# A change to a kernel

A Trainium2 kernel in Tile. Each change is traced through the code before it is run; then its result is given, and at the end why.

## The inputs

From the reference program:

~~~python
D_MODEL = 1024
BATCH = 1
SEQ = 1024
DEPTH = 2
CHUNK = 64
N_A_LAYERS = max(1, DEPTH // 2)
N_B_LAYERS = DEPTH - N_A_LAYERS
A_HEADS = 16
A_HEAD_DIM = D_MODEL // A_HEADS
A_LEFT_CHUNKS = 8
A_BAND = (A_LEFT_CHUNKS + 1) * CHUNK
A_MAX_REL = 2 * CHUNK
B_HEADS = 16
B_NOPE_DIM = 64
B_ROPE_DIM = 32
B_V_DIM = 64
B_Q_LORA = 384
B_KV_LORA = 256
ROPE_THETA = 10000.0
Q_BLOCK = 128
FFN_DIM = 2816
CONV_WIDTH = 3
NORM_EPS = 1e-6
NEG_INF = -1e30
kernel_name = "yoco_chunkrel_mla_convffn_adaln"
_drawn_inputs = setup_inputs
def setup_inputs(seed: int = 0) -> dict:
    key = jax.random.key(seed)
    ks = iter(jax.random.split(key, 40))
    D = D_MODEL
    def nrm(shape, scale):
        return jax.random.normal(next(ks), shape, jnp.float32) * scale
    def gain(shape):
        return 1.0 + nrm(shape, 0.02)
    x = nrm((BATCH, SEQ, D), 1.0)
    c = nrm((BATCH, D), 1.0)
    positions = (jnp.arange(SEQ, dtype=jnp.int32)[None, :]
                 + jax.random.randint(next(ks), (BATCH, 1), 0, 4096, dtype=jnp.int32))
    return {
        "x": x,
        "c": c,
        "positions": positions,
        "mod_w": nrm((DEPTH, D, 6 * D), 0.5 * D ** -0.5),
        "mod_b": nrm((DEPTH, 6 * D), 0.02),
        "norm1_g": gain((DEPTH, D)),
        "norm2_g": gain((DEPTH, D)),
        "a_wqkv": nrm((N_A_LAYERS, D, 3 * A_HEADS * A_HEAD_DIM), D ** -0.5),
        "a_wo": nrm((N_A_LAYERS, A_HEADS * A_HEAD_DIM, D), (A_HEADS * A_HEAD_DIM) ** -0.5),
        "a_rel_bias": nrm((N_A_LAYERS, A_HEADS, 2 * A_MAX_REL + 1), 0.5),
        "kv_mod_w": nrm((D, 2 * D), 0.5 * D ** -0.5),
        "kv_mod_b": nrm((2 * D,), 0.02),
        "kv_norm_g": gain((D,)),
        "b_wdkv": nrm((D, B_KV_LORA), D ** -0.5),
        "b_kv_lat_norm_g": gain((B_KV_LORA,)),
        "b_wuk": nrm((B_KV_LORA, B_HEADS * B_NOPE_DIM), B_KV_LORA ** -0.5),
        "b_wuv": nrm((B_KV_LORA, B_HEADS * B_V_DIM), B_KV_LORA ** -0.5),
        "b_wkr": nrm((D, B_ROPE_DIM), D ** -0.5),
        "b_wdq": nrm((N_B_LAYERS, D, B_Q_LORA), D ** -0.5),
        "b_q_norm_g": gain((N_B_LAYERS, B_Q_LORA)),
        "b_wuq": nrm((N_B_LAYERS, B_Q_LORA, B_HEADS * B_NOPE_DIM), B_Q_LORA ** -0.5),
        "b_wqr": nrm((N_B_LAYERS, B_Q_LORA, B_HEADS * B_ROPE_DIM), B_Q_LORA ** -0.5),
        "b_wo": nrm((N_B_LAYERS, B_HEADS * B_V_DIM, D), (B_HEADS * B_V_DIM) ** -0.5),
        "f_win": nrm((DEPTH, D, 2 * FFN_DIM), D ** -0.5),
        "f_conv_w": nrm((DEPTH, CONV_WIDTH, 2 * FFN_DIM), CONV_WIDTH ** -0.5),
        "f_conv_b": nrm((DEPTH, 2 * FFN_DIM), 0.02),
        "f_wout": nrm((DEPTH, FFN_DIM, D), FFN_DIM ** -0.5),
        "final_g": gain((D,)),
    }
def setup_inputs(seed=0):
    import zlib
    import numpy as np
    out = dict(_drawn_inputs(seed))
    spreads = {}
    factors = {'norm1_g': 8.0,
     'norm2_g': 6.308,
     'a_rel_bias': 3.32,
     'kv_mod_b': 8.0,
     'kv_norm_g': 8.0,
     'b_kv_lat_norm_g': 34.917,
     'b_wkr': 3.607,
     'b_q_norm_g': 8.0,
     'b_wqr': 3.593,
     'f_conv_b': 6.956,
     'final_g': 9.873}
    for name, (base, spread) in spreads.items():
        noise = np.random.default_rng([zlib.crc32(name.encode()), seed]).standard_normal(out[name].shape)
        drawn = base * np.exp(spread * noise) if base else spread * noise
        out[name] = __import__('jax').numpy.asarray(drawn.astype(out[name].dtype))
    for name, factor in factors.items():
        out[name] = (out[name] * factor).astype(out[name].dtype)
    return out
~~~

## The kernel

This version passes the check below. Parts that the changes do not touch are left out, as marked.

~~~python
import math
from contextlib import ExitStack
import numpy as np
import concourse.bass as bass
import concourse.tile as tile
from concourse import mybir
from concourse.masks import make_identity
from concourse._compat import with_exitstack
F32 = mybir.dt.float32
F32R = mybir.dt.float32r
I32 = mybir.dt.int32
AF = mybir.ActivationFunctionType
ALU = mybir.AluOpType
PSUM = bass.MemoryType.PSUM
DRAM = bass.MemoryType.DRAM
P = 128
D = 1024
S = 1024
KT = D // P
HF = 512
NF = 22
EPS = 1e-6
NEG = -1e30
SH1, SC1, G1, SH2, SC2, G2 = range(6)
LEAD = 12
class Fill:
    def __init__(self):
        self.q, self.credit = [], 0.0
    def add(self, gens, due=0):
        self.q += [(g, due) for g in gens]
    def step(self):
        while self.q:
            try:
                next(self.q[0][0])
                return True
            except StopIteration:
                self.q.pop(0)
        return False
    def pull(self, n):
        self.credit += n
        while self.credit >= 1:
            self.credit -= 1
            if not self.step():
                self.credit = 0.0
    def until(self, u):
        while any(d <= u for _, d in self.q):
            if not self.step():
                break
            self.credit -= 1
# ... lines 50 to 57 left out
):
    nc = tc.nc
    V, A, G, T = nc.vector, nc.scalar, nc.gpsimd, nc.tensor
    load = nc.sync.dma_start
    ctx.enter_context(tc.manual_schedule(engines={mybir.EngineType.PE}))
    def pool(name, bufs=1, **kw):
        return tc.tile_pool(name=name, bufs=bufs, reuse_waits="tile", **kw)
    def halves(hf):
        return slice(hf * HF, (hf + 1) * HF)
    cp = ctx.enter_context(pool("cp"))
    hp_ = ctx.enter_context(pool("hnp"))
    dp = ctx.enter_context(tc.tile_pool(name="dp", bufs=1, space=DRAM))
    h0_d = dp.tile([KT, P, S], F32, name="h0_d")
    o_d = [dp.tile([2, KT, P, S], F32, name=f"o_d{l}") for l in range(2)]
    ident = cp.tile([P, P], F32, name="ident")
    make_identity(nc, ident)
    ones = cp.tile([P, P], F32, name="ones")
    G.memset(ones, 1.0)
    def vec(name, src, shape):
        t = cp.tile(shape, F32, name=name)
        load(t, src)
        return t
# ... lines 80 to 82 left out
    cact = cp.tile([P, KT], F32, name="cact")
    A.activation(cact, c_in, AF.Tanh, scale=0.5)
    V.scalar_tensor_tensor(cact, cact, 1.0, c_in, op0=ALU.add, op1=ALU.mult)
    V.tensor_scalar(cact, cact, 0.5, None, op0=ALU.mult)
    mods = cp.tile([P, 112], F32, name="mods")
    def mod(l, j):
        return mods[:, l * 48 + j * 8 : l * 48 + j * 8 + 8]
    def matvec(mp, stage, srcs, per, tag, nacc):
        acc = mp.tile([P, 512], F32, tag=tag, name="macc", bufs=nacc)
        for i, src in enumerate(srcs):
            t = mp.tile([P, per, 512], F32, tag=tag + "w", name="mw", bufs=stage)
            load(t, src)
            for j in range(per):
                kt = i * per + j
                if kt == 0:
                    V.tensor_scalar(acc, t[:, j], cact[:, 0:1], None, op0=ALU.mult)
                else:
                    V.scalar_tensor_tensor(acc, t[:, j], cact[:, kt : kt + 1], acc, op0=ALU.mult, op1=ALU.add)
        return acc
    def columns(ps, acc):
        for i in range(4):
            T.matmul(ps[:, i : i + 1], acc[:, i * P : (i + 1) * P], ones[:, 0:1], start=True, stop=True)
    def mod_rest(mp, psf, ch, nacc=1):
        acc = matvec(mp, 4 - nacc, [mod_r[ch, :, k : k + 1, :] for k in range(KT)], 1, "mr", nacc)
        def finish():
            ps = psf()
            columns(ps, acc)
            m0 = 16 + 4 * ch
            V.tensor_tensor(mods[:, m0 : m0 + 4], ps[:, 0:4], mb[:, m0 : m0 + 4], op=ALU.add)
        return finish
    def gain(name, g, sc):
        t = cp.tile([P, KT], F32, name=name)
        V.scalar_tensor_tensor(t, sc, 1.0, g, op0=ALU.add, op1=ALU.mult)
        return t
    def move(dst, src):
        load(dst.bitcast(F32), src.bitcast(F32))
    def loader(st_pool, w_pool, width, nst, nw, tag="w"):
        def go(src, n):
            st = st_pool.tile([P, width], F32, tag="wst", name="wst", bufs=nst)
            load(st[:, :n], src)
            h = w_pool.tile([P, width], F32R, tag=tag + "H", name="wH", bufs=nw)
            lo = w_pool.tile([P, width], F32R, tag=tag + "L", name="wL", bufs=nw)
            A.copy(h[:, :n], st[:, :n])
            G.tensor_tensor(lo[:, :n], st[:, :n], h[:, :n].bitcast(F32), op=ALU.subtract)
            return h, lo
        return go
    def gemm_k(ps, w, aH, aL, k, nk):
        for i, (lhs, rhs) in enumerate(((w[0], aH), (w[0], aL), (w[1], aH))):
            T.matmul(ps, lhs[:, k * P : (k + 1) * P], rhs(k), start=k == 0 and i == 0, stop=k == nk - 1 and i == 2)
    def gemm(ps, w, a, nk=KT, hook={}):
        for k in range(nk):
            gemm_k(ps, w, a[0], a[1], k, nk)
            if k in hook:
                hook[k]()
    def gemm_gen(psf, wf, a, nk, post):
        w = wf()
        ps = psf()
        for k in range(nk):
            gemm_k(ps, w, a[0], a[1], k, nk)
            if k == nk - 1:
                post(ps)
            yield
    def split(h, lo, src, eh, el):
        if eh is A:
            A.copy(h, src)
        else:
            eh.tensor_copy(h, src)
        el.tensor_tensor(lo, src, h.bitcast(F32), op=ALU.subtract)
    def tmp512(np_):
        return np_.tile([P, HF], F32, tag="nt", name="nt", bufs=4)
    def square_into(np_, acc, src, first):
        if first:
            A.activation(acc, src, AF.Square)
        else:
            sq = tmp512(np_)
            A.activation(sq, src, AF.Square)
            V.tensor_tensor(acc, acc, sq, op=ALU.add)
    def refine(r, v, t):
        V.tensor_tensor(t, r, r, op=ALU.mult)
        V.tensor_tensor(t, t, v, op=ALU.mult)
        V.tensor_scalar(t, t, -0.5, 1.5, op0=ALU.mult, op1=ALU.add)
        V.tensor_tensor(r, r, t, op=ALU.mult)
    def rstd_of(np_, psf, acc, dim):
        ps = psf()
        for n in range(4):
            T.matmul(ps[:, n : n + 1], acc[:, n * P : (n + 1) * P], ones[:, 0:1], start=True, stop=True)
        v, r, t = (np_.tile([P, 4], F32, tag=f"n4{z}", name="n4", bufs=1) for z in "vrt")
# ... lines 170 to 176 left out
        def spread():
            ps = psf()
            for n in range(4):
                ns = slice(n * P, (n + 1) * P)
                T.matmul(ps[:, ns], ones, dg[:, ns], start=True, stop=True)
            A.copy(acc, ps)
        return spread
    def rstd_col(pl, ss):
        V.tensor_scalar(ss, ss, 1.0 / D, EPS, op0=ALU.mult, op1=ALU.add)
        rs = pl.tile([P, 1], F32, tag="rs", name="rs", bufs=2)
        rt = pl.tile([P, 1], F32, tag="rt", name="rt", bufs=2)
        A.activation(rt, ss, AF.Sqrt)
        V.reciprocal(rs, rt)
        refine(rs, ss, rt)
        return rs
    def hn_tiles(hf):
        return (
            hp_.tile([P, KT, HF], F32R, tag=f"hnH{hf}", name=f"hnH{hf}"),
            hp_.tile([P, KT, HF], F32R, tag=f"hnL{hf}", name=f"hnL{hf}"),
        )
    def modulate(np_, h, hf, rstd, gv, sh):
        tH, tL = hn_tiles(hf)
        for k in range(KT):
            t1 = tmp512(np_)
            V.tensor_tensor(t1, h[hf][k], rstd, op=ALU.mult)
            t2 = tmp512(np_)
            A.activation(t2, t1, AF.Identity, bias=sh[:, k : k + 1], scale=gv[:, k : k + 1])
            split(tH[:, k], tL[:, k], t2, A if k % 4 else V, G if k % 4 else V)
        return tH, tL
    def act(hn_):
        return (lambda k: hn_[0][:, k, :], lambda k: hn_[1][:, k, :])
    def scores(ap, pss, npP, i, k0, score, in1, scale, cneg):
        n = P * (i + 1 - k0)
        sp = 1 if n <= HF else 2
        w = n // sp
        pt = ap.tile([P, n], F32, tag="p", name="p", bufs=npP)
        m = ap.tile([P, 2], F32, tag="m", name="m", bufs=4)
        for z in range(sp):
            s = pss.tile([P, HF], F32, tag="s", name="s")
            score(s[:, :w], i, k0 * P + z * w, w)
            V.tensor_tensor_reduce(
                out=pt[:, z * w : (z + 1) * w], in0=s[:, :w], in1=in1(n, z, sp, w),
                scale=1.0, scalar=-3e38, op0=ALU.add, op1=ALU.max, accum_out=m[:, z : z + 1],
            )
        nm = ap.tile([P, 1], F32, tag="nm", name="nm", bufs=4)
        if sp == 1:
            V.tensor_scalar(nm, m[:, 0:1], -scale, None, op0=ALU.mult)
        else:
            V.scalar_tensor_tensor(nm, m[:, 0:1], m[:, 1:2], cneg, op0=ALU.max, op1=ALU.mult)
        l = ap.tile([P, 1], F32, tag="l", name="l", bufs=4)
        A.activation(pt, pt, AF.Exp, bias=nm, scale=scale, accum_out=l)
        rl = ap.tile([P, 1], F32, tag="rl", name="rl", bufs=4)
        V.reciprocal(rl, l)
        G.tensor_scalar(pt, pt, rl, 1.0, op0=ALU.mult, op1=ALU.mult)
        return pt, k0
    def slot_groups(j, kt_lo):
        i0, i1 = 2 * j, 2 * j + 1
        both = list(range(kt_lo(i1), i0 + 1))
        single = [(k, 0) for k in range(kt_lo(i0), kt_lo(i1))] + [(i1, 1)]
        groups = [[(k, b) for k in both[g : g + 2] for b in range(2)] for g in range(0, len(both), 2)]
        if len(groups[-1]) == 2 and len(single) <= 2:
            groups[-1] += single
        else:
            groups.append(single)
        return groups
    def attention(units, ap, pss, pst, pso, npP, npT, kt_lo, env, scale, skew, fill, rate, before, begin, done, lead=0):
        cneg = ap.tile([P, 1], F32, tag="cneg", name="cneg")
        G.memset(cneg, -scale)
        pts, queue, pos = {}, [], {}
        def emit_s(u, b):
            if u < len(units):
                score, in1, _ = env(units[u])
                i = 2 * units[u][1] + b
                pts.setdefault(u, [None, None])[b] = scores(ap, pss, npP, i, kt_lo(i), score, in1, scale, cneg)
        def emit_t(u, gr):
            pT = pst.tile([P, HF], F32, tag="t", name="pT")
            for q, (k, b) in enumerate(gr):
                pt, k0 = pts[u][b]
                T.transpose(pT[:, q * P : (q + 1) * P], pt[:, (k - k0) * P : (k - k0 + 1) * P], ident)
            w = len(gr) * P
            tt = ap.tile([P, 2, HF], F32R, tag="pT", name="pTs", bufs=npT)
            A.copy(tt[:, 0, :w], pT[:, :w])
            V.tensor_tensor(tt[:, 1, :w], pT[:, :w], tt[:, 0, :w].bitcast(F32), op=ALU.subtract)
            return tt
        def emit_v(u, gr, tt, first, last):
            if first:
                pos[u] = pso.tile([P, HF], F32, tag="o", name="po")
            po = pos[u]
            vst = env(units[u])[2]
            mms, q = [], 0
            while q < len(gr):
                k, b = gr[q]
                nq = 2 if q + 1 < len(gr) and gr[q + 1][0] == k else 1
                mms += [(k, b, nq, q, z) for z in range(2)]
                q += nq
            for n, (k, b, nq, q, z) in enumerate(mms):
                T.matmul(
                    po[:, b * P : (b + nq) * P], vst(k), tt[:, z, q * P : (q + nq) * P],
                    start=first and n == 0, stop=last and n == len(mms) - 1, skip_group_check=True,
                )
            if last:
                tmp = ap.tile([P, 256], F32, tag="otmp", name="otmp", bufs=1)
                A.copy(tmp[0:64, :], po[64:128, 0:256])
                done(units[u], lambda dst: V.tensor_tensor(dst, po[0:64, 0:256], tmp[0:64, :], op=ALU.add))
                del pts[u]
        before(0)
        begin(0)
        fill.pull(lead)
        emit_s(0, 0)
        emit_s(0, 1)
        for u in range(len(units)):
            groups = slot_groups(units[u][1], kt_lo)
            r = rate(u)
            for gi, gr in enumerate(groups):
                if gi == 0:
                    if u + 1 < len(units):
                        fill.until(u + 1)
                        before(u + 1)
                    emit_s(u + 1, 0)
                if gi == min(1, len(groups) - 1):
                    emit_s(u + 1, 1)
                tt = emit_t(u, gr)
                fill.pull(r / 2)
                queue.append((u, gr, tt, gi == 0, gi == len(groups) - 1))
                if len(queue) > skew:
                    emit_v(*queue.pop(0))
                if gi == 0 and u:
                    begin(u)
                fill.pull(r / 2)
        while queue:
            emit_v(*queue.pop(0))
            fill.pull(1)
    def store_o(ap, l, pair, j, oF, rows):
        oh = ap.tile([P, 256], F32R, tag="oh", name="oh", bufs=1)
        ol = ap.tile([P, 256], F32R, tag="ol", name="ol", bufs=1)
        split(oh[rows], ol[rows], oF[rows], V, G)
        ts = slice(j * 256, (j + 1) * 256)
        move(o_d[l][0, pair, rows, ts], oh[rows])
        move(o_d[l][1, pair, rows, ts], ol[rows])
# ... lines 316 to 319 left out
    pp = pro.enter_context(pool("pro"))
    psp = pro.enter_context(pool("psp", space=PSUM))
    xts, pend_x = [], []
    for i in range(S // P):
        xt = pp.tile([P, D], F32, tag=f"xt{i}", name="xt")
        load(xt, x[i * P : (i + 1) * P, :])
        xts.append(xt)
    for xt in xts:
        sq = pp.tile([P, D], F32, tag="sq", name="sq", bufs=2)
        ss = pp.tile([P, 1], F32, tag="ss", name="ss", bufs=2)
        A.activation(sq, xt, AF.Square)
        s8 = pp.tile([P, 8], F32, tag="s8", name="s8", bufs=2)
        V.tensor_reduce(s8, sq.rearrange("p (a b) -> p a b", a=8), axis=mybir.AxisListType.X, op=ALU.add)
        V.tensor_reduce(ss, s8, axis=mybir.AxisListType.X, op=ALU.add)
        rs = rstd_col(pp, ss)
        V.tensor_scalar(xt, xt, rs, None, op0=ALU.mult)
    hn = [hn_tiles(hf) for hf in range(2)]
    accs = [psp.tile([P, HF], F32, tag=f"a{n}", name="acc") for n in range(6)]
    g1v = cp.tile([P, KT], F32, name="ga1")
    w0 = {}
    def pro_gemm(k):
        for n in range(6):
            which, hf = (1, 2, 0)[n // 2], n % 2
            a = act(hn[hf])
            gemm_k(accs[n], w0[which], a[0], a[1], k, KT)
    for q in range(4):
# ... lines 346 to 352 left out
        ps = psp.tile([P, HF], F32, tag="x", name="psm", bufs=2)
# ... lines 354 to 358 left out
        for k in (2 * q, 2 * q + 1):
            for hf in range(2):
                ps = psp.tile([P, 4, P], F32, tag="x", name="psx", bufs=2)
# ... lines 362 to 371 left out
    pi = pp.tile([P, P], I32, name="pi")
    load(pi, positions)
    rc = pp.tile([P, 1], F32, name="rc")
    load(rc, inv_freq)
    ang = pp.tile([P, P], F32, name="ang")
    V.tensor_copy(ang, pi)
    V.tensor_scalar(ang, ang, rc, None, op0=ALU.mult)
    nn = pp.tile([P, P], F32, name="nn")
    big = 1.5 * 2.0**23
    V.tensor_scalar(nn, ang, 1.0 / (2 * math.pi), None, op0=ALU.mult)
    V.tensor_scalar(nn, nn, big, None, op0=ALU.add)
# ... lines 383 to 389 left out
    hpi = pp.tile([P, 1], F32, name="hpi")
    G.memset(hpi, math.pi / 2)
    tr = pp.tile([P, 3, P], F32, name="tr")
# ... lines 393 to 396 left out
    trig_d = dp.tile([3, 16, S], F32, name="trig_d")
# ... lines 398 to 401 left out
    with ExitStack() as st:
# ... lines 403 to 405 left out
        psg = lambda: psA.tile([P, HF], F32, tag="g", name="pg", bufs=2)
        class Tagged:
            def __init__(self, tag, bufs):
                self.tag, self.bufs = tag, bufs
            def tile(self, shape, dt, tag, name):
                return psA.tile(shape, dt, tag=self.tag, name=name, bufs=self.bufs)
        pss, pst, pso = Tagged("s", 3), Tagged("t", 2), Tagged("o", 1)
        heads, biases, later = {}, {}, []
        def stack(ps, tiles):
            for e in range(2):
                t, t2 = tiles[e]
                r, o = slice(64 * e, 64 * e + 64), slice(64 - 64 * e, 128 - 64 * e)
                A.copy(t[r, :], ps[r, :])
                V.tensor_tensor(t[o, :], ps[r, :], t[r, :].bitcast(F32), op=ALU.subtract)
                if t2 is not None:
                    move(t2[r, :], t[o, :])
                    move(t2[o, :], t[r, :])
        def new_heads(pair):
            ka = [ap.tile([P, S], F32R, tag="KA", name="KA", bufs=4) for _ in range(2)]
            vst = ap.tile([P, KT, 2, P], F32R, tag="vst", name="vst", bufs=2)
            heads[pair] = ([[None, None], [None, None]], [[None, None], [None, None]], ka, vst)
        def take(pair, which, hf, ps):
            qa, qb, ka, vst = heads[pair]
            if which == 0:
                for e in range(2):
                    qa[e][hf] = ap.tile([P, HF], F32R, tag="QA", name="QA", bufs=6)
                    qb[e][hf] = ap.tile([P, HF], F32R, tag="QB", name="QB", bufs=6)
                stack(ps, [(qa[e][hf], qb[e][hf]) for e in range(2)])
            elif which == 1:
                stack(ps, [(ka[e][:, halves(hf)], None) for e in range(2)])
            else:
                vf = ap.tile([P, HF], F32, tag="vf", name="vf", bufs=2)
                A.copy(vf, ps)
                later.append((vf, vst, hf))
        def v_turn():
            while later:
                vf, vst, hf = later.pop(0)
                pT = pst.tile([P, 4, P], F32, tag="t", name="pvT")
                for q in range(4):
                    T.transpose(pT[:, q], vf[:, q * P : (q + 1) * P], ident)
                for e in range(2):
                    hi = vst[:, hf * 4 : hf * 4 + 4, e, 0:64]
                    A.copy(hi, pT[:, :, 64 * e : 64 * e + 64])
                    V.tensor_tensor(
                        vst[:, hf * 4 : hf * 4 + 4, e, 64:128], pT[:, :, 64 * e : 64 * e + 64], hi.bitcast(F32),
                        op=ALU.subtract,
                    )
        def pair_gens(pair):
            ws = {}
            def wf(which):
                if which not in ws:
                    ws[which] = load_w(wqkv[8 * which + pair], 1024)
                return ws[which]
            def one(which, hf):
                if which == 1 and hf == 0:
                    new_heads(pair)
                for i, _ in enumerate(
                    gemm_gen(psg, lambda: wf(which), act(hn[hf]), KT, lambda ps: take(pair, which, hf, ps))
                ):
                    if i == 3:
                        v_turn()
                    yield
            return [one(w, hf) for hf in range(2) for w in (1, 0, 2)]
        def kt_lo(i):
            return max(0, i - 4)
        def load_bias(pair):
            biases[pair] = []
            for e in range(2):
                bt = ap.tile([P, 640], F32, tag="bias", name="bias", bufs=2)
                load(bt, rel[2 * pair + e])
                G.tensor_scalar(bt, bt, 8.0, 1.0, op0=ALU.mult, op1=ALU.mult)
                G.memset(bt[64:128, 0:64], NEG)
                G.memset(bt[0:64, 576:640], NEG)
                biases[pair].append(bt)
        def env(unit):
            pair, j, e = unit
            qa, qb, ka, vst = heads[pair]
            bias = biases[pair][e]
            def score(dst, i, c0, w):
                hf, qi = divmod(i, 4)
                qs, ks = slice(qi * P, (qi + 1) * P), slice(c0, c0 + w)
                T.matmul(dst, qa[e][hf][:, qs], ka[e][:, ks], start=True, stop=False)
                T.matmul(dst, qb[e][hf][:, qs], ka[e][:, ks], start=False, stop=True)
            def in1(n, z, sp, w):
                return bias[:, 640 - n + z * w : 640 - n + (z + 1) * w]
            return score, in1, lambda k: vst[:, k, e, :]
        oFs, fill, mfin = {}, Fill(), []
        def before(u):
            pair, j, e = units[u]
            if j == 0 and e == 0:
                load_bias(pair)
            if u and j % 2 == 0 and e == 0:
                v_turn()
        def begin(u):
            pair, j, e = units[u]
            if j == 0 and e == 0:
                if pair < 7:
                    gens = pair_gens(pair + 1)
                    fill.add(gens[:3], 8 * pair + 8)
                    fill.add(gens[3:], 8 * pair + 12)
                if mfin:
                    mfin.pop()()
                mfin.append(mod_rest(mp, psg, pair))
        def done(unit, add):
            pair, j, e = unit
            if e == 0:
                oFs[j] = ap.tile([P, 256], F32, tag="oF", name="oF", bufs=2)
            add(oFs[j][64 * e : 64 * e + 64, :])
            if e == 1:
                store_o(ap, 0, pair, j, oFs[j], slice(0, P))
        new_heads(0)
        for n in (0, 4, 2, 1, 5, 3):
            take(0, (1, 2, 0)[n // 2], n % 2, accs[n])
        units = [(pair, j, e) for pair in range(8) for j in range(4) for e in range(2)]
        attention(units, ap, pss, pst, pso, 4, 5, kt_lo, env, 0.125, 2, fill, lambda u: 2.5, before, begin, done, LEAD)
        mfin.pop()()
    def new_h(pl):
        return [[pl.tile([P, HF], F32, tag=f"h{hf}_{m}", name=f"h{hf}_{m}") for m in range(KT)] for hf in range(2)]
    def mix_tail(hT, l, wo, init, np_):
        hn = [None, None]
        with ExitStack() as st:
            sp = st.enter_context(pool(f"wo{l}"))
            psw = st.enter_context(pool(f"psw{l}", space=PSUM))
            psg = lambda: psw.tile([P, HF], F32, tag="g", name="pwo", bufs=3)
            init(sp, psw)
            o = []
            for hf in range(2):
                tH, tL = hn_tiles(hf)
                for k in range(KT):
                    move(tH[:, k], o_d[l][0, k, :, halves(hf)])
                    move(tL[:, k], o_d[l][1, k, :, halves(hf)])
                o.append((tH, tL))
            gv = gain(f"gm{l}", ng[:, 2 + l], mod(l, SC2))
            acc = [np_.tile([P, HF], F32, tag=f"acc{hf}", name="acc") for hf in range(2)]
            lw = loader(wp, sp, 1024, 2, 5, "wo")
            ws = {}
            def norm(hf, psf):
                spread = rstd_of(np_, psf, acc[hf], D)
                def rest():
                    spread()
                    hn[hf] = modulate(np_, hT, hf, acc[hf], gv, mod(l, SH2))
                return rest
            order = [(m, hf) for b in (0, 4) for hf in range(2) for m in range(b, b + 4)]
            for n, (m, hf) in enumerate(order):
                if m not in ws:
                    ws[m] = lw(wo[m], 1024)
                ps = psg()
                gemm(ps, ws[m], act(o[hf]))
                V.scalar_tensor_tensor(hT[hf][m], ps, mod(l, G1)[:, m : m + 1], hT[hf][m], op0=ALU.mult, op1=ALU.add)
                square_into(np_, acc[hf], hT[hf][m], m == 0)
                if n == 12:
                    rest = norm(0, psg)
                if n == 13:
                    rest()
            return hn, lambda psf: norm(1, psf)
    def ffn(hT, l, hn, norm1, fp, psf, extra, tail):
        cw = fp.tile([P, 3, 44], F32, name="cw")
        load(cw, conv_w[:, l])
        cb = fp.tile([P, 44], F32, name="cb")
        load(cb, conv_b[:, l])
        psg = lambda: psf.tile([P, HF], F32, tag="g", name="pg", bufs=2)
# ... lines 567 to 589 left out
        def tile_gen(f, z, hf):
            if hf == 0:
                ws[f, z] = load_w(win[l, f, z], 1024)
                us[f, z] = psf.tile([P, 2, HF], F32, tag="s", name="pu", bufs=3)
                ys[f, z] = fp.tile([P, S], F32, tag=f"y{z}", name="y", bufs=1)
                if z == 1:
                    gs[f] = tuple(fp.tile([P, S], F32R, tag="g" + n, name="g" + n, bufs=3) for n in "HL")
# ... lines 597 to 607 left out
        def wout_tile(fs, m, hf):
            ms, ts = slice(m * P, (m + 1) * P), halves(hf)
            ps = psg()
            mms = [(wos[f][i], gs[f][j], ts) for f in fs for i, j in ((0, 0), (0, 1), (1, 0))]
            for i, (lhs, rhs, t) in enumerate(mms):
                T.matmul(ps, lhs[:, ms], rhs[:, t], start=i == 0, stop=i == len(mms) - 1)
            V.scalar_tensor_tensor(hT[hf][m], ps, mod(l, G2)[:, m : m + 1], hT[hf][m], op0=ALU.mult, op1=ALU.add)
# ... lines 615 to 617 left out
        for n, (f, z, hf) in enumerate(order):
# ... lines 619 to 638 left out
        for n, (fs, m, hf) in enumerate(wq):
# ... lines 640 to 642 left out
    qg = vec("qg", q_g, [P, 3])
    n_st = ctx.enter_context(ExitStack())
    hT = new_h(n_st.enter_context(pool("h0")))
    npool = n_st.enter_context(pool("norm0"))
    def init_x(sp, psw):
        for hf in range(2):
            xs = []
            for n in range(4):
                xt = sp.tile([P, D], F32, tag="xr", name="xr", bufs=4)
                load(xt, x[(4 * hf + n) * P : (4 * hf + n + 1) * P, :])
                xs.append(xt)
            for k in range(KT):
                ps = psw.tile([P, 4, P], F32, tag="x", name="psx", bufs=4)
                for n in range(4):
                    T.transpose(ps[:, n], xs[n][:, k * P : (k + 1) * P], ident)
                if k % 2:
                    V.tensor_copy(hT[hf][k], ps.rearrange("p a b -> p (a b)"))
                else:
                    A.copy(hT[hf][k], ps.rearrange("p a b -> p (a b)"))
    hn, norm1 = mix_tail(hT, 0, a_wo, init_x, npool)
    hkv = [None, None]
    acc = [npool.tile([P, HF], F32, tag=f"acc{hf}", name="acc") for hf in range(2)]
# ... lines 665 to 669 left out
        gkv, nxt = [], []
        def norm_kv(hf, psf):
            spread = rstd_of(npool, psf, acc[hf], D)
            def rest():
                spread()
                if not gkv:
                    gkv.append(gain("gkv", ng[:, 4], mods[:, 104:112]))
                hkv[hf] = modulate(npool, hT, hf, acc[hf], gkv[0], mods[:, 96:104])
            return rest
        def tail0(hf, m, n, psg):
            square_into(npool, acc[hf], hT[hf][m], m == 0)
            load(h0_d[m, :, halves(hf)], hT[hf][m])
            if n == 9:
                nxt.append(norm_kv(0, psg))
            if n == 11:
                nxt.pop()()
# ... lines 686 to 689 left out
    cos = bp.tile([P, S], F32, name="cos")
    sin = bp.tile([P, S], F32, name="sin")
# ... lines 692 to 695 left out
    ckH = bp.tile([P, 2, S], F32R, name="ckH")
    ckL = bp.tile([P, 2, S], F32R, name="ckL")
# ... lines 698 to 701 left out
    def rope(pl, src, hf, dH, dL):
        ts = halves(hf)
        raw = pl.tile([P, HF], F32, tag="rraw", name="rraw")
        A.copy(raw, src)
        sh = pl.tile([P, HF], F32, tag="rsh", name="rsh")
        V.stream_shuffle(sh, raw, mask=swap)
        V.tensor_tensor(raw, raw, cos[:, ts], op=ALU.mult)
        V.tensor_tensor(sh, sh, sin[:, ts], op=ALU.mult)
        V.tensor_tensor(raw, raw, sh, op=ALU.add)
        split(dH, dL, raw, V, G)
    vgrp = {}
    def v_gen(g, load_b, psg):
        vt = hp_.tile([P, KT, 4, P], F32R, tag="hnH0" if g % 2 == 0 else "hnL0", name="vt")
# ... lines 715 to 729 left out
    with ExitStack() as st:
        kp = st.enter_context(pool("kv"))
        psk = st.enter_context(pool("psk", space=PSUM))
        psg = lambda: psk.tile([P, HF], F32, tag="g", name="pg", bufs=4)
        psn = lambda: psk.tile([P, HF], F32, tag="n", name="pn", bufs=2)
        def latent(hn_, w, raw, la, first, hook):
            ps = psg()
            gemm(ps, w, act(hn_), KT, hook)
            A.activation(la if first else raw, ps, AF.Square)
            if not first:
                V.tensor_tensor(la, la, raw, op=ALU.add)
            V.tensor_copy(raw, ps)
        def finish(hf, raws, la, gv, dim, dst):
            spread = rstd_of(npool, psn, la, dim)
            def rest():
                spread()
                dH, dL = dst()
                ts = halves(hf)
                for m, raw in enumerate(raws):
                    V.tensor_tensor(raw, raw, la, op=ALU.mult)
                    A.activation(raw, raw, AF.Identity, scale=gv[:, m : m + 1])
                    split(dH[:, m, ts], dL[:, m, ts], raw, V, V)
            return rest
        stash = {}
        def first_of(name, fn):
            return lambda: stash.__setitem__(name, fn())
        def then(name, *more):
            def go():
                stash.pop(name)()
                for f in more:
                    f()
            return go
# ... lines 762 to 764 left out
        def ck_finish(hf):
            return lambda: finish(hf, *ckr[hf], latg, 256, lambda: (ckH, ckL))
        def hn1_make(hf):
            def go():
                hn1[hf] = modulate(npool, hT, hf, acc[hf], gb1, mod(1, SH1))
            return go
# ... lines 771 to 774 left out
        for hf in range(2):
            raws = [kp.tile([P, HF], F32, tag=f"ck{hf}{m}", name="ckraw") for m in range(2)]
            la = kp.tile([P, HF], F32, tag=f"la{hf}", name="la", bufs=1)
# ... lines 778 to 781 left out
            kr = kp.tile([P, HF], F32, tag=f"kr{hf}", name="kr")
# ... lines 783 to 788 left out
        def cq_tiles():
            if not cq:
                cq.append(hp_.tile([P, 4, S], F32R, tag="hnH1", name="cqH"))
                cq.append(hp_.tile([P, 4, S], F32R, tag="hnL1", name="cqL"))
            return cq
        qraw = []
        def cq_finish(hf):
            return lambda: finish(hf, *qraw[hf], qg, 384, cq_tiles)
# ... lines 797 to 800 left out
        for hf in range(2):
            raws = [kp.tile([P, HF], F32, tag=f"cq{hf}{m}", name="cqraw") for m in range(3)]
            la = kp.tile([P, HF], F32, tag=f"la{hf}", name="la", bufs=1)
# ... lines 804 to 808 left out
        def k_rope(hf):
            rope(kp, krr[hf], hf, cqH[:, 3, halves(hf)], cqL[:, 3, halves(hf)])
# ... lines 811 to 814 left out
        for n, _ in enumerate(vg0):
# ... lines 816 to 819 left out
        for _ in vg1:
# ... lines 821 to 823 left out
    wb = b_st.enter_context(pool("wb", side="right"))
    load_b = loader(wb, wb, 512, 2, 3)
    with ExitStack() as st:
        ap = st.enter_context(pool("attB"))
        psB = st.enter_context(pool("psB", space=PSUM))
        psg = lambda: psB.tile([P, HF], F32, tag="g", name="pg", bufs=2)
        class TaggedB:
            def __init__(self, tag, bufs):
                self.tag, self.bufs = tag, bufs
            def tile(self, shape, dt, tag, name):
                return psB.tile(shape, dt, tag=self.tag, name=name, bufs=self.bufs)
        pss, pst, pso = TaggedB("s", 3), TaggedB("t", 2), TaggedB("o", 1)
        mask = ap.tile([P, 576], F32, name="mask")
        G.memset(mask, 0.0)
        G.memset(mask[0:64, 512:576], NEG)
        qrs, heads = {}, {}
        def qr_gen(g):
            w = load_b(wqr[g], 384)
            qrs[g] = [None, None]
            for hf in range(2):
                ts = halves(hf)
                qh = ap.tile([P, HF], F32R, tag=f"qrH{hf}", name="qrH", bufs=1)
                ql = ap.tile([P, HF], F32R, tag=f"qrL{hf}", name="qrL", bufs=1)
                qrs[g][hf] = (qh, ql)
                yield from gemm_gen(
                    psg, lambda: w, (lambda k: cqH[:, k, ts], lambda k: cqL[:, k, ts]), 3,
                    lambda ps: rope(ap, ps, hf, qh, ql),
                )
        def head_gen(pair):
            hs = []
            for e in range(2):
                t = {n: ap.tile([P, S], F32R, tag="t" + n, name="t" + n, bufs=3) for n in ("qH", "qL", "kH", "kL")}
# ... lines 856 to 863 left out
            heads[pair] = hs
            def put(which, hf, ps):
                ts = halves(hf)
                for e in range(2):
                    t = heads[pair][e]
                    r = slice(64 * e, 64 * e + 64)
                    dH, dL = t[which + "H"], t[which + "L"]
                    A.copy(dH[0:64, ts], ps[r, :])
                    V.tensor_tensor(dL[0:64, ts], ps[r, :], dH[0:64, ts].bitcast(F32), op=ALU.subtract)
            for which, src, n, (cH, cL) in (("k", wuk, 2, (ckH, ckL)), ("q", wuq, 3, (cqH, cqL))):
                w = load_b(src[pair], n * P)
                for hf in range(2):
# ... lines 876 to 879 left out
                    )
        def env(unit):
            pair, j, e = unit
            vt, t = vgrp[pair // 2], heads[pair][e]
            def score(dst, i, c0, w):
                qs, ks = slice(i * P, (i + 1) * P), slice(c0, c0 + w)
                for n, (a, b) in enumerate((("qH", "kH"), ("qL", "kH"), ("qH", "kL"))):
                    T.matmul(dst, t[a][0:96, qs], t[b][0:96, ks], start=n == 0, stop=n == 2)
            def in1(n, z, sp, w):
                return mask[:, 576 - w : 576] if z == sp - 1 else mask[:, 0:w]
            return score, in1, lambda k: vt[:, k, 2 * (pair % 2) + e, :]
        fill = Fill()
        def before(u):
            pair, j, e = units[u]
            return
        def begin(u):
            pair, j, e = units[u]
            if j:
                return
            g = pair // 2
            if e == 0:
                if pair % 2 == 0 and 1 <= g + 1 < 4 and g:
                    fill.add([v_gen(g + 1, load_b, psg)], 8 * pair + 16)
                if pair % 2 == 1 and g + 1 < 4:
                    fill.add([qr_gen(g + 1)], 8 * pair + 4)
            elif pair < 7:
                fill.add([head_gen(pair + 1)], 8 * pair + 8)
        def done(unit, add):
            pair, j, e = unit
            oF = ap.tile([P, 256], F32, tag="oF", name="oF", bufs=2)
            rows = slice(64 * e, 64 * e + 64)
            add(oF[rows, :])
            store_o(ap, 1, pair, j, oF, rows)
        for gen in (qr_gen(0), head_gen(0)):
            for _ in gen:
                pass
        units = [(pair, j, e) for pair in range(8) for e in range(2) for j in range(4)]
        attention(units, ap, pss, pst, pso, 4, 4, lambda i: 0, env, 96.0**-0.5, 2, fill, lambda u: 1.1, before, begin, done)
    b_st.close()
    wp = ctx.enter_context(pool("wp2", side="right"))
    load_w = loader(wp, wp, 1024, 2, 3)
    n2 = ctx.enter_context(ExitStack())
    npool = n2.enter_context(pool("norm1"))
    hT = new_h(n2.enter_context(pool("h1")))
    def init_h(sp, psw):
        for hf in range(2):
            for m in range(KT):
                load(hT[hf][m], h0_d[m, :, halves(hf)])
    hn, norm1 = mix_tail(hT, 1, b_wo, init_h, npool)
    with ExitStack() as st:
        fp = st.enter_context(pool("ffn1"))
        psf = st.enter_context(pool("psf1", space=PSUM))
        fg = fp.tile([P, D], F32, name="fg")
        load(fg, final_g)
        def final(hf):
            for q in range(4):
                ps = psf.tile([P, 2, HF], F32, tag="s", name="pfin", bufs=3)
# ... lines 937 to 939 left out
                junk = fp.tile([P, S], F32, tag=f"y{q % 2}", name="junk", bufs=1)
                ss = npool.tile([P, 1], F32, tag="ss", name="ss", bufs=2)
                A.activation(junk, u, AF.Square, accum_out=ss)
                rs = rstd_col(npool, ss)
                ot = fp.tile([P, S], F32, tag="gH" if q % 2 else "gL", name="ot", bufs=3)
# ... lines 945 to 947 left out
        def tail1(hf, m, n, psg):
            if n == 9:
                final(0)
            if n == 15:
                final(1)
        ffn(hT, 1, hn, norm1, fp, psf, [], tail1)
def _layout(i):
    f = np.ascontiguousarray
    def cols(a):
        return f(a.reshape(a.shape[0] // P, P, -1).transpose(1, 0, 2)) if a.ndim == 2 else f(a.reshape(-1, P).T)
    def stat(w, n=P):
        k, m = w.shape
        return f(w.reshape(k // P, P, m // n, n).transpose(2, 1, 0, 3).reshape(m // n, P, k // P * n))
# ... lines 961 to 970 left out
    return {
# ... lines 972 to 985 left out
        "wkr": stat(np.tile(i["b_wkr"], (1, 4)))[0],
# ... lines 987 to 996 left out
        "inv_freq": f(np.tile(inv, 8)[:, None]),
    }
_OUT = ((1, S, D), "float32")
def kernel(**inputs):
# ... lines 1001 to 1004 left out
    for name, a in _layout({k: np.asarray(v) for k, v in inputs.items()}).items():
        a = np.ascontiguousarray(a)
        arrays[f"in_{name}_dram"] = a
        args.append(nc.dram_tensor(f"in_{name}_dram", a.shape, mybir.dt.from_np(a.dtype), kind="ExternalInput").ap())
    o = nc.dram_tensor("out_dram", (S, D), F32, kind="ExternalOutput").ap()
# ... lines 1010 to 1014 left out
~~~

## The check

Each version is built for the chip and then run in the instruction-level simulator with its race detector on. The run must end, and the outputs must be finite and agree with the reference within bounds. A version can fail by a data race, a semaphore race, a deadlock, NaN or inf, wrong values, a read of memory that it has not written, or a refusal by the build. The simulator fills memory that was never written with NaN and refuses most reads of bytes that still belong to an earlier tile. Tile gives a tile its slot at its first write; tiles of one tag take their slots in the order in which the code first writes them, while other ready work may be reordered; a deadlock over slots is found when the kernel is built. The race detector takes semaphore waits and drains, with what follows from them, as order. Queue order serves between TensorE's matmuls and transposes, except in the row-tile case below; on another engine it does not order a compute instruction's write after an earlier compute instruction's read, whatever the distance. It also counts as data races, when nothing orders them, two engines on one PSUM bank and 32-partition quadrant, reads included; two matmuls from different row tiles of one tiling mode into one bank and quadrant; and two Pool instructions in which different Q7 cores both read or both write the same 16 partitions, the cores being counted from each operand's start partition. A wait on an engine's compute instruction covers its earlier compute instructions. Most reads of SBUF or PSUM bytes last written under another tensor's name are refused, padding included.

## Change 1, to the kernel above

~~~diff
--- before.py
+++ after.py
@@ -205,11 +205,12 @@
         return tH, tL
     def act(hn_):
         return (lambda k: hn_[0][:, k, :], lambda k: hn_[1][:, k, :])
-    def scores(ap, pss, npP, i, k0, score, in1, scale, cneg):
+    def scores(ap, pss, npP, npS, i, k0, score, in1, scale, cneg):
         n = P * (i + 1 - k0)
         sp = 1 if n <= HF else 2
         w = n // sp
-        pt = ap.tile([P, n], F32, tag="p", name="p", bufs=npP)
+        small = npS and n <= HF
+        pt = ap.tile([P, n], F32, tag="ps" if small else "p", name="p", bufs=npS if small else npP)
         m = ap.tile([P, 2], F32, tag="m", name="m", bufs=4)
         for z in range(sp):
             s = pss.tile([P, HF], F32, tag="s", name="s")
@@ -239,7 +240,7 @@
         else:
             groups.append(single)
         return groups
-    def attention(units, ap, pss, pst, pso, npP, npT, kt_lo, env, scale, skew, fill, rate, before, begin, done, lead=0):
+    def attention(units, ap, pss, pst, pso, npP, npS, npT, kt_lo, env, scale, skew, fill, rate, before, begin, done, lead=0, reach=4):
         cneg = ap.tile([P, 1], F32, tag="cneg", name="cneg")
         G.memset(cneg, -scale)
         pts, queue, pos = {}, [], {}
@@ -247,7 +248,7 @@
             if u < len(units):
                 score, in1, _ = env(units[u])
                 i = 2 * units[u][1] + b
-                pts.setdefault(u, [None, None])[b] = scores(ap, pss, npP, i, kt_lo(i), score, in1, scale, cneg)
+                pts.setdefault(u, [None, None])[b] = scores(ap, pss, npP, npS, i, kt_lo(i), score, in1, scale, cneg)
         def emit_t(u, gr):
             pT = pst.tile([P, HF], F32, tag="t", name="pT")
             for q, (k, b) in enumerate(gr):
@@ -279,25 +280,29 @@
                 A.copy(tmp[0:64, :], po[64:128, 0:256])
                 done(units[u], lambda dst: V.tensor_tensor(dst, po[0:64, 0:256], tmp[0:64, :], op=ALU.add))
                 del pts[u]
-        before(0)
+        groups = [slot_groups(un[1], kt_lo) for un in units]
+        nxt, dist = [0], [0]
+        def ahead(u, gi):
+            while nxt[0] < len(units) and dist[0] < 2 * reach:
+                v = nxt[0]
+                if v > u + 2:
+                    break
+                fill.until(v)
+                before(v)
+                emit_s(v, 0)
+                emit_s(v, 1)
+                nxt[0] += 1
+                dist[0] += 2 * len(groups[v])
         begin(0)
         fill.pull(lead)
-        emit_s(0, 0)
-        emit_s(0, 1)
         for u in range(len(units)):
-            groups = slot_groups(units[u][1], kt_lo)
             r = rate(u)
-            for gi, gr in enumerate(groups):
-                if gi == 0:
-                    if u + 1 < len(units):
-                        fill.until(u + 1)
-                        before(u + 1)
-                    emit_s(u + 1, 0)
-                if gi == min(1, len(groups) - 1):
-                    emit_s(u + 1, 1)
+            for gi, gr in enumerate(groups[u]):
+                ahead(u, gi)
                 tt = emit_t(u, gr)
+                dist[0] -= 2
                 fill.pull(r / 2)
-                queue.append((u, gr, tt, gi == 0, gi == len(groups) - 1))
+                queue.append((u, gr, tt, gi == 0, gi == len(groups[u]) - 1))
                 if len(queue) > skew:
                     emit_v(*queue.pop(0))
                 if gi == 0 and u:
@@ -327,10 +332,11 @@
     for xt in xts:
         sq = pp.tile([P, D], F32, tag="sq", name="sq", bufs=2)
         ss = pp.tile([P, 1], F32, tag="ss", name="ss", bufs=2)
-        A.activation(sq, xt, AF.Square)
-        s8 = pp.tile([P, 8], F32, tag="s8", name="s8", bufs=2)
-        V.tensor_reduce(s8, sq.rearrange("p (a b) -> p a b", a=8), axis=mybir.AxisListType.X, op=ALU.add)
-        V.tensor_reduce(ss, s8, axis=mybir.AxisListType.X, op=ALU.add)
+        s4 = pp.tile([P, 4], F32, tag="s4", name="s4", bufs=2)
+        for n in range(4):
+            ns = slice(256 * n, 256 * n + 256)
+            A.activation(sq[:, ns], xt[:, ns], AF.Square, accum_out=s4[:, n : n + 1])
+        V.tensor_reduce(ss, s4, axis=mybir.AxisListType.X, op=ALU.add)
         rs = rstd_col(pp, ss)
         V.tensor_scalar(xt, xt, rs, None, op0=ALU.mult)
     hn = [hn_tiles(hf) for hf in range(2)]
@@ -415,25 +421,31 @@
             for e in range(2):
                 t, t2 = tiles[e]
                 r, o = slice(64 * e, 64 * e + 64), slice(64 - 64 * e, 128 - 64 * e)
-                A.copy(t[r, :], ps[r, :])
-                V.tensor_tensor(t[o, :], ps[r, :], t[r, :].bitcast(F32), op=ALU.subtract)
-                if t2 is not None:
+                if t2 is None:
+                    A.copy(t[r, :], ps[r, :])
+                    V.tensor_tensor(t[o, :], ps[r, :], t[r, :].bitcast(F32), op=ALU.subtract)
+                else:
+                    A.activation(t[r, :], ps[r, :], AF.Copy, scale=0.125)
+                    V.scalar_tensor_tensor(
+                        t[o, :], ps[r, :], 0.125, t[r, :].bitcast(F32), op0=ALU.mult, op1=ALU.subtract
+                    )
                     move(t2[r, :], t[o, :])
                     move(t2[o, :], t[r, :])
         def new_heads(pair):
             ka = [ap.tile([P, S], F32R, tag="KA", name="KA", bufs=4) for _ in range(2)]
-            vst = ap.tile([P, KT, 2, P], F32R, tag="vst", name="vst", bufs=2)
-            heads[pair] = ([[None, None], [None, None]], [[None, None], [None, None]], ka, vst)
+            heads[pair] = [[[None, None], [None, None]], [[None, None], [None, None]], ka, None]
         def take(pair, which, hf, ps):
             qa, qb, ka, vst = heads[pair]
             if which == 0:
                 for e in range(2):
-                    qa[e][hf] = ap.tile([P, HF], F32R, tag="QA", name="QA", bufs=6)
-                    qb[e][hf] = ap.tile([P, HF], F32R, tag="QB", name="QB", bufs=6)
+                    qa[e][hf] = ap.tile([P, HF], F32R, tag="QA", name="QA", bufs=5)
+                    qb[e][hf] = ap.tile([P, HF], F32R, tag="QB", name="QB", bufs=5)
                 stack(ps, [(qa[e][hf], qb[e][hf]) for e in range(2)])
             elif which == 1:
                 stack(ps, [(ka[e][:, halves(hf)], None) for e in range(2)])
             else:
+                if hf == 0:
+                    vst = heads[pair][3] = ap.tile([P, KT, 2, P], F32R, tag="vst", name="vst", bufs=2)
                 vf = ap.tile([P, HF], F32, tag="vf", name="vf", bufs=2)
                 A.copy(vf, ps)
                 later.append((vf, vst, hf))
@@ -457,7 +469,7 @@
                     ws[which] = load_w(wqkv[8 * which + pair], 1024)
                 return ws[which]
             def one(which, hf):
-                if which == 1 and hf == 0:
+                if which == 2 and hf == 0:
                     new_heads(pair)
                 for i, _ in enumerate(
                     gemm_gen(psg, lambda: wf(which), act(hn[hf]), KT, lambda ps: take(pair, which, hf, ps))
@@ -465,22 +477,19 @@
                     if i == 3:
                         v_turn()
                     yield
-            return [one(w, hf) for hf in range(2) for w in (1, 0, 2)]
+            return [one(w, hf) for hf in range(2) for w in (2, 1, 0)]
         def kt_lo(i):
             return max(0, i - 4)
-        def load_bias(pair):
-            biases[pair] = []
-            for e in range(2):
-                bt = ap.tile([P, 640], F32, tag="bias", name="bias", bufs=2)
-                load(bt, rel[2 * pair + e])
-                G.tensor_scalar(bt, bt, 8.0, 1.0, op0=ALU.mult, op1=ALU.mult)
-                G.memset(bt[64:128, 0:64], NEG)
-                G.memset(bt[0:64, 576:640], NEG)
-                biases[pair].append(bt)
+        def load_bias(pair, e):
+            bt = ap.tile([P, 640], F32, tag="bias", name="bias", bufs=2)
+            load(bt, rel[2 * pair + e])
+            G.memset(bt[64:128, 0:64], NEG)
+            G.memset(bt[0:64, 576:640], NEG)
+            biases[pair, e] = bt
         def env(unit):
             pair, j, e = unit
             qa, qb, ka, vst = heads[pair]
-            bias = biases[pair][e]
+            bias = biases[pair, e]
             def score(dst, i, c0, w):
                 hf, qi = divmod(i, 4)
                 qs, ks = slice(qi * P, (qi + 1) * P), slice(c0, c0 + w)
@@ -492,8 +501,6 @@
         oFs, fill, mfin = {}, Fill(), []
         def before(u):
             pair, j, e = units[u]
-            if j == 0 and e == 0:
-                load_bias(pair)
             if u and j % 2 == 0 and e == 0:
                 v_turn()
         def begin(u):
@@ -506,6 +513,8 @@
                 if mfin:
                     mfin.pop()()
                 mfin.append(mod_rest(mp, psg, pair))
+            if j == 3 and pair < 7:
+                load_bias(pair + 1, e)
         def done(unit, add):
             pair, j, e = unit
             if e == 0:
@@ -513,14 +522,16 @@
             add(oFs[j][64 * e : 64 * e + 64, :])
             if e == 1:
                 store_o(ap, 0, pair, j, oFs[j], slice(0, P))
+        load_bias(0, 0)
+        load_bias(0, 1)
         new_heads(0)
         for n in (0, 4, 2, 1, 5, 3):
             take(0, (1, 2, 0)[n // 2], n % 2, accs[n])
         units = [(pair, j, e) for pair in range(8) for j in range(4) for e in range(2)]
-        attention(units, ap, pss, pst, pso, 4, 5, kt_lo, env, 0.125, 2, fill, lambda u: 2.5, before, begin, done, LEAD)
+        attention(units, ap, pss, pst, pso, 4, 4, 4, kt_lo, env, 1.0, 2, fill, lambda u: 2.5, before, begin, done, LEAD)
         mfin.pop()()
     def new_h(pl):
-        return [[pl.tile([P, HF], F32, tag=f"h{hf}_{m}", name=f"h{hf}_{m}") for m in range(KT)] for hf in range(2)]
+        return [[pl.tile([P, HF], F32, tag=f"h{hf}_{m}", name=f"h{hf}_{m}") for m in range(KT)] for hf in (0, 1)]
     def mix_tail(hT, l, wo, init, np_):
         hn = [None, None]
         with ExitStack() as st:
@@ -642,19 +653,26 @@
     latg = vec("latg", lat_g, [P, 2])
     qg = vec("qg", q_g, [P, 3])
     n_st = ctx.enter_context(ExitStack())
-    hT = new_h(n_st.enter_context(pool("h0")))
+    hp0 = n_st.enter_context(pool("h0"))
+    xs0 = [[hp0.tile([P, HF], F32, tag=f"h1_{2 * n + z}", name="xs") for z in range(2)] for n in range(4)]
+    for n in range(4):
+        for z in range(2):
+            load(xs0[n][z], x[n * P : (n + 1) * P, halves(z)])
+    hT = [[hp0.tile([P, HF], F32, tag=f"h0_{m}", name=f"h0_{m}") for m in range(KT)], None]
     npool = n_st.enter_context(pool("norm0"))
     def init_x(sp, psw):
-        for hf in range(2):
-            xs = []
-            for n in range(4):
-                xt = sp.tile([P, D], F32, tag="xr", name="xr", bufs=4)
-                load(xt, x[(4 * hf + n) * P : (4 * hf + n + 1) * P, :])
-                xs.append(xt)
+        xs1 = []
+        for n in range(4):
+            xt = sp.tile([P, D], F32, tag="xr", name="xr", bufs=4)
+            load(xt, x[(4 + n) * P : (5 + n) * P, :])
+            xs1.append([xt[:, halves(z)] for z in range(2)])
+        for hf, xs in enumerate((xs0, xs1)):
+            if hf:
+                hT[1] = [hp0.tile([P, HF], F32, tag=f"h1_{m}", name=f"h1_{m}") for m in range(KT)]
             for k in range(KT):
                 ps = psw.tile([P, 4, P], F32, tag="x", name="psx", bufs=4)
                 for n in range(4):
-                    T.transpose(ps[:, n], xs[n][:, k * P : (k + 1) * P], ident)
+                    T.transpose(ps[:, n], xs[n][k // 4][:, k % 4 * P : (k % 4 + 1) * P], ident)
                 if k % 2:
                     V.tensor_copy(hT[hf][k], ps.rearrange("p a b -> p (a b)"))
                 else:
@@ -914,7 +932,7 @@
             for _ in gen:
                 pass
         units = [(pair, j, e) for pair in range(8) for e in range(2) for j in range(4)]
-        attention(units, ap, pss, pst, pso, 4, 4, lambda i: 0, env, 96.0**-0.5, 2, fill, lambda u: 1.1, before, begin, done)
+        attention(units, ap, pss, pst, pso, 4, 0, 4, lambda i: 0, env, 96.0**-0.5, 2, fill, lambda u: 1.1, before, begin, done)
     b_st.close()
     wp = ctx.enter_context(pool("wp2", side="right"))
     load_w = loader(wp, wp, 1024, 2, 3)
~~~

### Trace

1. Hunks in order.
   - `scores`: new `npS`; tag "ps" (bufs `npS`) when `npS and n <= HF`, else "p" (bufs `npP`).
   - `attention`: the fixed one-unit lookahead becomes `ahead`, bounded by `dist[0] < 2 * reach` and `v > u + 2`; `before(0)` and `emit_s(0, *)` move inside it.
   - Prologue: Square with four `accum_out` columns in "s4" replaces the "s8" reduction.
   - `stack`: Q is scaled by 0.125; K is unchanged.
   - `new_heads`/`take`: `vst` is made at which 2, hf 0; QA and QB go from 6 to 5 bufs.
   - `pair_gens`: order 2, 1, 0. `load_bias` is per (pair, e), without the multiply by 8, called from `begin` at j 3 and up front.
   - A's call: npP 4, npS 4, npT 4, scale 1.0. B's call: npP 4, npS 0, npT 4, scale 96**-0.5.
   - `init_x`: the first half of x preloads into tags h1_*; `hT[1]` is made later under the same tags.

2. Prologue. Each `A.activation(sq[:, ns], xt[:, ns], AF.Square, accum_out=s4[:, n : n + 1])` writes its own s4 column; n = 0..3 covers 1024 columns. All four are written before `V.tensor_reduce(ss, s4, ...)`, and ss is written whole. Closed.

3. Q scaling. Before: exp(0.125·(qk + 8·bias)). Now q is 0.125·q, bias is unscaled and scale is 1.0, the same value. High part `A.activation(..., AF.Copy, scale=0.125)`; low part ps·0.125 − high, with one PSUM tensor and one SBUF tensor. `cneg` becomes −1.0 and nm is −max. NEG without the factor 8 still underflows in Exp. Closed.

4. V order in A. For pair 0 the takes run n = 0, 4, 2, 1, 5, 3; n = 2 is (which 2, hf 0), so `vst` exists before n = 3 uses `heads[pair][3]`. For later pairs gen (2, 0) comes first and calls `new_heads`. `fill.pull(12)` passes i == 3 of the first gen, where `v_turn()` writes pair 0's vst, ahead of the first `emit_v`. Closed.

5. Lookahead in A. Groups per unit by `slot_groups` with `kt_lo = max(0, i - 4)`: j0 1, j1 2, j2 3, j3 3. In groups, the bound is outstanding < 4.
   - u 0, gi 0: outstanding 0, emit unit 0 (1), unit 1 (2), unit 2 (4); stop. After emit_t, 3.
   - u 1: emit unit 3 (5), then 4. u 2 gi 1: emit unit 4 (6).
   - u 4, 5, 6, each at gi 0 with 3 outstanding: emit units 5, 6, 7.
   - u 7 gi 0: emit unit 8 (4). gi 1: emit unit 9. u 8 gi 0 has 2 outstanding and emits unit 10, so the pattern repeats.

6. Is a bias missing? Unit 8 is scored at u 7 gi 0 and needs `biases[1, 0]`, loaded by `begin(6)`. Unit 9 is scored at u 7 gi 1 and needs `biases[1, 1]`, loaded by `begin(7)` at the end of gi 0. The two "bias" slots are freed by readers (scores of units 6 and 7) already issued then. Closed.

7. Slots of "ps" in A. At u 0 units 0, 1, 2 make six tiles of "ps" (n = 128, 256, 128, 256, 384, 512) on four slots, before any transpose. The fifth and sixth wait for unit 0's transposes. Does TensorE get that far? `manual_schedule(engines={mybir.EngineType.PE})` keeps TensorE in code order. Each stuck tile has sp = 1, so it holds one "s" bank: two of three. The fifth and sixth score matmuls can therefore run, and `emit_t(0, ...)` follows and frees both slots. u 1 with units 1, 2, 3 is the same. For j 2 and j 3, at most two units (four "p" tiles) are live. A goes through.

8. QA/QB at 5 bufs. Four belong to one pair; the next pair's hf 0 is written after roughly 24 fill steps, by which time units 0 to 3, the readers of the old hf 0, have had their scores issued (unit 3 at u 1). Closed. Space in A: ps adds 4 × 2048 = 8192 bytes; QA and QB give back 4096 and pT gives back 4096, so the net is zero.

9. `init_x`. Tags h1_0..h1_7 hold xs0; `hT[1][k]` is first written after the hf 1 transposes, which follow all hf 0 transposes in TensorE's order. `hT[0]` has its own tags. The slots free up; closed.

10. Lookahead in B. `kt_lo` is 0, so groups by j are: j0 both [0], 1; j1 both 0..2, 2; j2 both 0..4, 3; j3 both 0..6, 4. Units run j fastest: unit 0 is j0, unit 1 j1, unit 2 j2.
    - u 0, gi 0: outstanding 0, emit unit 0, now 1. 1 < 4: emit unit 1, now 3. 3 < 4 and v = 2 is not above u + 2: emit unit 2, now 6. Stop.
    - `begin(0)` adds nothing to `fill` in B (g = 0, e = 0, pair even), so nothing intervenes.
    - With npS = 0, `small` is 0 and all six tiles have tag "p" with `npP` = 4.

11. Can the fifth tile get a slot? Tiles 1 to 4 belong to units 0 and 1: i = 0, 1, 2, 3, n = 128, 256, 384, 512, sp = 1 each. Their last readers are the `T.transpose(...)` calls in `emit_t`, first called after `ahead(0, 0)` returns. Tile 5 (i = 4, n = 640) and tile 6 (i = 5, n = 768) have sp = 2, so each needs two "s" banks.
    - `pss = TaggedB("s", 3)`: three banks.
    - Scores s1 to s4 are consumed by `V.tensor_tensor_reduce` into tiles 1 to 4, so their banks come free.
    - s5 and s6 (tile 5) and s7 (tile 6, z 0) then fill all three banks.
    - s5 is drained by the `tensor_tensor_reduce` with `out=pt[:, 0:w]`, the first write of tile 5, which needs a "p" slot. All four are held until unit 0's transposes.
    - s8 (tile 6, z 1) needs a bank from s5, s6 or s7. In TensorE's code order s8's matmuls stand before unit 0's transposes.

12. Does reordering break the cycle? VectorE may be reordered, but every reduce that could free an "s" bank writes tile 5 or tile 6, and tiles of one tag are first written in code order. TensorE is manually ordered, so the transposes cannot pass s8. "p" slots are only freed by those transposes. The cycle: s8 waits for an "s" bank, the bank for the reduce into tile 5, that for a "p" slot, and the slot for transposes queued behind s8. The old loop held at most units u and u + 1, four tiles, exactly the four bufs.

13. The left-out parts of `head_gen` and `v_gen` only prepare operands and do not touch "p" or "s" of this chain.

14. Ranking. Phase A, the prologue and `init_x` show no fault. The third-unit lookahead in B closes a slot cycle at its first call of `ahead`, on every schedule. Forecast: the build finds a deadlock between "p" (4 slots, 6 wanted) and "s" (3 banks, 4 wanted).

Verdict before the run: it deadlocks (chance of passing: 4 in 100).

### Result

The version deadlocked.

~~~text
DeadlockException: Deadlock detected!
Tile tqH_13930 (needed by I-13934, InstDMACopy from kernel.py::118) is waiting for a slot of tag 'tqH' (without tag= or offset=, a tile's tag is its name) of pool 'attB' (bufs=3); all of that tag's slots are held by tqH_13457, tqH_13467, tqH_13920.
Tile tqL_13931 (needed by I-13935, InstDMACopy from kernel.py::118) is waiting for a slot of tag 'tqL' (without tag= or offset=, a tile's tag is its name) of pool 'attB' (bufs=3); all of that tag's slots are held by tqL_13458, tqL_13468, tqL_13921.
Tile tkH_13932 (needed by I-13938, InstDMACopy from kernel.py::118) is waiting for a slot of tag 'tkH' (without tag= or offset=, a tile's tag is its name) of pool 'attB' (bufs=3); all of that tag's slots are held by tkH_13459, tkH_13469, tkH_13922.
Tile tkL_13933 (needed by I-13939, InstDMACopy from kernel.py::118) is waiting for a slot of tag 'tkL' (without tag= or offset=, a tile's tag is its name) of pool 'attB' (bufs=3); all of that tag's slots are held by tkL_13460, tkL_13470, tkL_13923.
Tile p_13597 (needed by I-13603, InstCustomDveAnt from kernel.py::218) is waiting for a slot of tag 'p' (without tag= or offset=, a tile's tag is its name) of pool 'attB' (bufs=4); all of that tag's slots are held by p_13541, p_13555, p_13569, p_13583.
Tile s_13623 (needed by I-13624, InstMatmult from kernel.py::905) is waiting for a slot of tag 's' (without tag= or offset=, a tile's tag is its name) of pool 'psB' (bufs=3); all of that tag's slots are held by s_13599, s_13604, s_13618.
Tile wH_14664 (needed by I-14666, InstTensorCopy from kernel.py::125) is waiting for a slot of tag 'wH' (without tag= or offset=, a tile's tag is its name) of pool 'wb' (bufs=3); all of that tag's slots are held by wH_13942, wH_14087, wH_14296.
[cut]
~~~

## Trying a fix

Steps 10 to 12 found this. p_13597 is their tile 5, facing p_13541 to p_13583; s_13623 is tile 6's second score, facing s_13599, s_13604, s_13618. The tq, tk and wH lines likely follow. Phase B needs a one-unit limit; "ps" lets phase A keep two.

~~~diff
--- before.py
+++ after.py
@@ -286,5 +286,5 @@
             while nxt[0] < len(units) and dist[0] < 2 * reach:
                 v = nxt[0]
-                if v > u + 2:
+                if v > u + (2 if npS else 1):
                     break
                 fill.until(v)
~~~

In phase B only units u and u + 1 now hold "p" tiles: four tiles on four slots, and the slots of u - 1 are freed by transposes already emitted. When unit u begins unscored, `dist[0]` is 0, so it is still emitted in time. Phase A keeps its order; its two overflow "ps" tiles take two of three "s" banks. The risks are an earlier `fill.until` in a left-out generator, or a space or value fault hidden by the deadlock; both look small. Chance of passing: 85 in 100.

The patched version passed the check.

The pass confirms that limiting phase B to unit u + 1 cures the deadlock; the patched version was not run on a chip. It gives up phase B's third-unit lookahead. Phase A's reach of two units passed in the same run. The forecast's "earlier `fill.until`" is wrong: phase B calls it for u + 1 at unit u's first group or later, as the kernel did. Bounding `ahead` by tiles per tag should also mend it.

## Why change 1 failed

The check's text and `manual_schedule` give the rule: slots are taken at first write, in code order per tag, and TensorE keeps its code order. A lookahead may therefore emit more tiles than have slots only while every score matmul queued ahead of the releasing transposes can still get an "s" bank. `dist` counts groups and `v > u + 2` counts units; neither counts tiles. Before the change, lookahead reached only unit u + 1, at most four tiles.

On a chip. The build stops while the instructions are being ordered, so no program exists and nothing reaches a chip.

The trace in hindsight. The forecast was right. Step 11 decided it, on step 10's counts of 1, 3 and 6 outstanding groups. Step 13 rested on left-out lines of `head_gen` and `v_gen`; the stalled `head_gen` tiles in the message cleared in the patched version with no edit of their own, so they were waits behind the same stall. The patched version also passed with phase A's six "ps" tiles on four slots (step 7), the Q scaling (step 3) and the h1 reuse (step 9) unchanged, so the check found no fault in them. One detail of step 3 is off: `NEG` had no factor 8 before the change either, since the memsets followed the multiply; its weight in Exp rises from 0.125 to 1.0, and it still underflows.

To carry over. When a lookahead in a Tile kernel is bounded by work units, count the tiles of each tag it emits before their first release, and check whether stalled writers also hold the PSUM banks that the releasing, manually ordered TensorE instructions wait behind.
